# A change to a kernel

A Trainium2 kernel in raw Bass. Each change is traced through the code before it is run; then its result is given, and at the end why.

## The inputs

From the reference program:

~~~python
D_MODEL = 1024
BATCH = 1
SEQ = 1024
DEPTH = 1
RWKV_HEADS = 8
RWKV_HEAD_DIM = 64
RWKV_DIM = RWKV_HEADS * RWKV_HEAD_DIM
DECAY_LORA = 64
ICLR_LORA = 64
GATE_LORA = 128
RWKV_GN_EPS = 64e-5
FOX_HEADS = 8
FOX_HEAD_DIM = 64
FOX_DIM = FOX_HEADS * FOX_HEAD_DIM
Q_BLOCK = 128
SSM_HEADS = 16
SSM_HEAD_DIM = 64
SSM_DIM = SSM_HEADS * SSM_HEAD_DIM
SSM_GROUPS = 2
SSM_STATE = 128
CONV_WIDTH = 4
SSD_CHUNK = 128
SSM_CONV_DIM = SSM_DIM + 2 * SSM_GROUPS * SSM_STATE
NORM_EPS = 1e-5
N_BRANCHES = 3
RWKV_COLS = 3 * RWKV_DIM + DECAY_LORA + ICLR_LORA + GATE_LORA
FOX_COLS = 3 * FOX_DIM + FOX_HEADS
SSM_COLS = SSM_DIM + SSM_CONV_DIM + SSM_HEADS
GATE_COLS = N_BRANCHES * D_MODEL
OFF_FOX = RWKV_COLS
OFF_SSM = OFF_FOX + FOX_COLS
OFF_GATE = OFF_SSM + SSM_COLS
IN_COLS = OFF_GATE + GATE_COLS
N_EXPERTS = 32
N_EXPERT_GROUPS = 4
EXPERTS_PER_GROUP = N_EXPERTS // N_EXPERT_GROUPS
TOP_K = 2
D_EXPERT = 512
DISPATCH_BLOCK = 128
DEEPNORM_ALPHA = (2 * DEPTH) ** 0.25
~~~

The reference program's inputs, by name, type and shape:

~~~text
x: float32 [1, 1024, 1024]
w_in: float32 [1, 1024, 8984]
rwkv_mu: float32 [1, 1792]
rwkv_w0: float32 [1, 512]
rwkv_w_up: float32 [1, 64, 512]
rwkv_a0: float32 [1, 512]
rwkv_a_up: float32 [1, 64, 512]
rwkv_g_up: float32 [1, 128, 512]
rwkv_k_k: float32 [1, 512]
rwkv_k_a: float32 [1, 512]
rwkv_r_k: float32 [1, 512]
rwkv_gn_g: float32 [1, 512]
rwkv_gn_b: float32 [1, 512]
fox_f_bias: float32 [1, 8]
ssm_conv_w: float32 [1, 4, 1536]
ssm_conv_b: float32 [1, 1536]
ssm_dt_bias: float32 [1, 16]
ssm_a_log: float32 [1, 16]
ssm_d: float32 [1, 16]
ssm_norm_g: float32 [1, 1024]
gate_bias: float32 [1, 3, 1024]
w_br_rwkv: float32 [1, 512, 1024]
w_br_fox: float32 [1, 512, 1024]
w_br_ssm: float32 [1, 1024, 1024]
w_out: float32 [1, 1024, 1024]
ln1_g: float32 [1, 1024]
ln1_b: float32 [1, 1024]
router_w: float32 [1024, 32]
router_bias: float32 [32]
exp_w_gate: float32 [1, 32, 1024, 512]
exp_w_up: float32 [1, 32, 1024, 512]
exp_w_down: float32 [1, 32, 512, 1024]
ln2_g: float32 [1, 1024]
ln2_b: float32 [1, 1024]
~~~

## The kernel

This version passes the check below. Parts that the changes do not touch are left out, as marked.

~~~python
from contextlib import ExitStack
import numpy as np
import concourse.bass as bass
from concourse import mybir
F32 = mybir.dt.float32
F32R = mybir.dt.float32r
BF16 = mybir.dt.bfloat16
I32 = mybir.dt.int32
U32 = mybir.dt.uint32
ALU = mybir.AluOpType
ACT = mybir.ActivationFunctionType
AX = mybir.AxisListType
P = 128
D = 1024
T = 1024
KD = D // P
NT = T // P
HALF = 512
RH, HD = 8, 64
# ... lines 20 to 25 left out
E, EG, EPG = 32, 4, 8
DE = 512
FF = DE // P
OVER = 15
# ... lines 30 to 79 left out
    def __init__(self, eng, sem, per_round=0):
        self.eng, self.sem, self.n, self.base, self.per_round = eng, sem, 0, 0, per_round
# ... lines 82 to 90 left out
class Space:
# ... lines 92 to 103 left out
    def sb(self, name, shape, dt=F32):
        return self.ctx.enter_context(self.nc.sbuf_tensor(f"{self.stage}_sb_{name}", shape, dt))
    def ps(self, name, shape, dt=F32):
        return self.ctx.enter_context(self.nc.psum_tensor(f"{self.stage}_ps_{name}", shape, dt))
    def sem(self, name):
        self.sems.append(self.nc.alloc_semaphore(f"{self.stage}_{name}"))
        return self.sems[-1]
# ... lines 111 to 117 left out
def mat(k, name, n=P, at=0):
    m, at = (k.rwkv_mats, at - RWKV_MATS) if MATS[name] >= RWKV_MATS else (k.mats, at)
    return m[:, MATS[name] + at:MATS[name] + at + n]
# ... lines 121 to 127 left out
def project_parts(nc, out, w, x, halves=(0, 1)):
    for half in halves:
# ... lines 130 to 142 left out
        self.high, self.low = [k.next_high, s.sb("w_high", [P, KD, P], F32R)], [k.next_low, s.sb("w_low", [P, KD, P], F32R)]
        self.loaded, self.rounded, self.ready, self.stood = (s.sem(n) for n in (
            "w_loaded", "w_rounded", "w_ready", "w_stood"))
        self.used = used
# ... lines 147 to 166 left out
        self.high, self.low = [k.next_high, s.sb("w_high", [P, KD, P], F32R)], [k.next_low, s.sb("w_low", [P, KD, P], F32R)]
        self.loaded, self.rounded, self.ready, self.stood = (s.sem(n) for n in (
            "w_loaded", "w_rounded", "w_ready", "w_stood"))
        self.used = used
# ... lines 171 to 194 left out
        self.high, self.low = ([t[:, b * self.HK:(b + 1) * self.HK, :] for b in range(2)] for t in (k.next_high, k.next_low))
        self.loaded, self.rounded, self.ready, self.stood = (s.sem(n) for n in (
            "w_loaded", "w_rounded", "w_ready", "w_stood"))
        self.used = used
# ... lines 199 to 212 left out
def rwkv_inputs(nc, k):
    with Space(nc, "ri") as s:
# ... lines 215 to 227 left out
        ps_x, ps_t = s.ps("x", [P, 2, HALF]), s.ps("t", [P, 2, HALF])
# ... lines 229 to 245 left out
        x_in, first_in = [s.sem(f"x_in{c}") for c in range(KD)], [s.sem(f"first_in{n}") for n in range(6)]
# ... lines 247 to 411 left out
                        last = nc.tensor.transpose(by_chunk(out)[:, c, :], src(c), mat(k, "ident"))
# ... lines 413 to 727 left out
def rwkv_chunks(nc, k):
    with Space(nc, "rc") as s:
# ... lines 730 to 736 left out
        x, xt = ([k.room[:, 5 + 2 * n + b, :].rearrange("p (h t) -> p h t", h=RH) for b in range(2)] for n in range(2))
# ... lines 738 to 742 left out
        ps_g = s.ps("g", [P, 2, HALF])
        ps_l = [s.ps(f"l{n}", [P, HALF]) for n in range(2)]
        ps_p, ps_y = s.ps("p", [P, HALF]), s.ps("y", [P, HALF])
        loaded, x_in = ([s.sem(f"{n}{b}") for b in range(2)] for n in ("loaded", "x_in"))
        prod, masked = ([s.sem(f"{n}{o}") for o in range(2)] for n in ("prod", "masked"))
        used, gate_kept, gate_out = (s.sem(n) for n in ("used", "gate_kept", "gate_out"))
# ... lines 749 to 1081 left out
def rwkv_merge(nc, k):
    with Space(nc, "ro") as s:
# ... lines 1084 to 1087 left out
        high_o, low_o = (s.sb(f"{n}_o", [P, RT, T], F32R) for n in ("high", "low"))
        w_b = s.sb("w_b", [P, RT, P])
        high_b, low_b = ([s.sb(f"{m}_b{b}", [P, RT, P], F32R) for b in range(2)] for m in ("high", "low"))
# ... lines 1091 to 1094 left out
        ps_v, ps_g = (s.ps(n, [P, 2, HALF]) for n in "vg")
# ... lines 1096 to 1286 left out
        qk_high, qk_low = ([s.sb(f"qk_{n}{b}", [P, T], F32R) for b in range(2)] for n in ("high", "low"))
        c_high, c_low = (s.sb(f"c_{n}", [FH, T], F32R) for n in ("high", "low"))
# ... lines 1289 to 1294 left out
        ps = [s.ps(f"t{b}", [P, 2, HALF]) for b in range(2)]
# ... lines 1296 to 1437 left out
                v.tensor_copy(last_row[:, :], mat(k, "ident")[:, P - 1:P].to_broadcast([P, P])).then_inc(row_ready, 1)
# ... lines 1439 to 1566 left out
                        t = nc.tensor.transpose(ps_u[:, j, :], p_short[:, j * P:(j + 1) * P], mat(k, "ident"))
# ... lines 1568 to 1573 left out
                        t = nc.tensor.transpose(ps_t[:, j, :], p_long[:, j * P:(j + 1) * P], mat(k, "ident"))
# ... lines 1575 to 1578 left out
                        t = nc.tensor.transpose(ps_t[:, j, :], p_long[:, j * P:(j + 1) * P], mat(k, "ident"))
# ... lines 1580 to 1617 left out
                        m = nc.tensor.transpose(ps_t[:, (i % 2) * 4 + t, :], o[:, i, t * P:(t + 1) * P], mat(k, "ident"))
# ... lines 1619 to 1682 left out
                v.tensor_copy(eye[:, :], mat(k, "ident")).then_inc(consts, 1)
                v.tensor_scalar(far[:, :], mat(k, "before"), NEG, None, ALU.mult).then_inc(consts, 1)
# ... lines 1685 to 1731 left out
        ps = [s.ps(f"t{b}", [P, 2, HALF]) for b in range(2)]
# ... lines 1733 to 1765 left out
                        m = nc.tensor.transpose(ps_t[:, c, :], out[b][:, c * P:(c + 1) * P], mat(k, "ident"))
# ... lines 1767 to 1873 left out
def ssm_mix(nc, k):
    PAIRS, PER = SH // 2, ST // SG
    with Space(nc, "sm") as s:
# ... lines 1877 to 1884 left out
        ps_y, ps_f, ps_d = (s.ps(n, [P, NT, P]) for n in ("y", "f", "d"))
# ... lines 1886 to 2168 left out
def merge_branch(nc, k, n, made):
    n_c, at, o = RT, n * RT, k.mixer_oT
    with Space(nc, f"mg{n}") as s:
        w_b = s.sb("w_b", [P, RT, P])
        high_b, low_b = ([s.sb(f"{m}_b{b}", [P, RT, P], F32R) for b in range(2)] for m in ("high", "low"))
# ... lines 2174 to 2176 left out
        ps_g = [s.ps(f"g{b}", [P, 2, HALF]) for b in range(2)]
# ... lines 2178 to 2195 left out
        with s.block() as block:
# ... lines 2197 to 2227 left out
            def _(pe):
                pe.sem_inc(g_done, 2)
                pe.sem_inc(b_done, 2)
                for r in range(KD // 2):
                    for b in range(2):
                        i = 2 * r + b
                        if i < n_own:
                            pe.wait_ge(g_ready, i + 1)
                            w.project(nc, k, ps_g[b], i, b).then_inc(g_done, 1)
# ... lines 2237 to 2269 left out
            def _(dve):
                dve.sem_inc(termed, 2)
                dve.sem_inc(merged, 2)
                for c in range(n_c):
                    dve.wait_ge(o_rounded, c + 1)
                    nc.vector.tensor_tensor(low_o[c], o[:, c, :], high_o[c], ALU.subtract).then_inc(o_ready, 1)
# ... lines 2276 to 2296 left out
def merge_ssm(nc, k):
    gates = [k.mixer_oT[:, c, :] for c in range(RT)] + [k.ssm[:, ST + c, :] for c in range(NCONV - ST)]
    with Space(nc, "mg2") as s:
        term = [k.ssm_zs, k.ssm_acc]
        banks = [s.ps(f"g{b}", [P, 2, HALF]) for b in range(4)]
        ps = banks[2:] + banks[:2]
        (used, gate_kept, o_rounded, o_ready, termed, summed, before_in) = (s.sem(m) for m in (
# ... lines 2304 to 2318 left out
        with s.block() as block:
# ... lines 2320 to 2338 left out
            def _(pool):
# ... lines 2340 to 2343 left out
                nc.gpsimd.tensor_copy(k.first_high, k.merged[:, :, 0:P]).then_inc(first_rounded, 1)
            @block.tensor
            def _(pe):
                pe.sem_inc(used, 2)
                for t in range(n_own):
# ... lines 2349 to 2352 left out
                    if t == n_own - 1:
# ... lines 2354 to 2358 left out
                        m.then_inc(used, 1)
                    else:
                        w.project(nc, k, ps[t % 4], t, t % 2).then_inc(used, 1)
# ... lines 2362 to 2368 left out
                for i in range(KD):
# ... lines 2370 to 2384 left out
                    last.then_inc(used, 1)
            @block.scalar
            def _(act):
# ... lines 2388 to 2399 left out
                for i in range(n_own):
                    act.wait_ge(used, i + 3)
                    nc.scalar.activation(gates[i], flat(ps[i % 4]), ACT.Sigmoid, bias=col(k, "gate_bias", 2 * KD + i)
                                         ).then_inc(gate_kept, 1)
                    if i == n_own - 2:
                        act.wait_ge(half_left, 1)
                        act.wait_ge(normed, PER)
                        for half in range(2):
                            if half == 1:
                                act.wait_ge(used, n_own + 2)
# ... lines 2410 to 2418 left out
            def _(dve):
# ... lines 2420 to 2432 left out
                for half in range(2):
                    for c in range(ST):
                        dve.wait_ge(o_rounded, half * ST + c + 1)
                        nc.vector.tensor_tensor(k.x_low[:, c, tokens[half]], k.ssm[:, c, tokens[half]],
                                                k.x_high[:, c, tokens[half]], ALU.subtract).then_inc(o_ready, 1)
                dve.wait_ge(before_in, 16)
                for i in range(KD - 1):
# ... lines 2440 to 2444 left out
                    dve.wait_ge(used, n_own + i + 3)
# ... lines 2446 to 2450 left out
                    if i == 2:
                        dve.wait_ge(first_w_rounded, 1)
                        nc.vector.tensor_tensor(k.first_w_low, k.w_out_raw[0], k.first_w_high, ALU.subtract).then_inc(first_w_ready, 1)
# ... lines 2454 to 2456 left out
                for half, ready in ((0, (half_done, 1)), (1, (used, n_own + KD + 2))):
# ... lines 2458 to 2463 left out
                    if half == 0:
# ... lines 2465 to 2467 left out
                        nc.vector.tensor_tensor(k.first_low, k.merged[:, :, 0:P], k.first_high, ALU.subtract).then_inc(first_ready, 1)
                dve.wait_ge(last_summed, 2)
                dve.wait_ge(first_ready, 1)
def layer_norm(nc, dve, link, r, out, ln, mv, stats, sd, halves, stood, aggregated, wait_root):
    v = nc.vector
    link(v.bn_stats(stats[:, 0, :], r[:, 0:HALF]))
    v.bn_stats(stats[:, 1, :], r[:, HALF:D]).then_inc(halves, 1)
    wait_apart(dve, halves, aggregated[2], stood)
# ... lines 2476 to 2481 left out
def choose_experts(nc, k, link, bias, grids, rows, lo, hi):
# ... lines 2483 to 2486 left out
    def first_of_max(values, index, n, width, one_hot, value):
# ... lines 2488 to 2492 left out
        link(tt(one_hot, index, first[:, 0:n].unsqueeze(2).to_broadcast(shape), ALU.is_equal))
# ... lines 2494 to 2497 left out
    link(tt(sel, k.aff[:, lo:hi, :], bias[:, :].unsqueeze(1).to_broadcast([P, n_t, E]), ALU.add))
# ... lines 2499 to 2503 left out
    of_group = g_one.unsqueeze(2).to_broadcast([P, n_t * EG, EPG])
    link(tt(by_group(oh1), by_group(oh1), of_group, ALU.mult))
    link(tt(by_group(oh2), by_group(oh2), of_group, ALU.mult))
EARLY = NT - 2
UNUSED = 2 * T
def out_project(nc, k):
    with Space(nc, "op") as s:
# ... lines 2511 to 2513 left out
        high, low = ([first, s.sb(f"{n}1", [P, KD, P], F32R)] for n, first in (("high", k.first_high), ("low", k.first_low)))
        r = [s.sb(f"r{b}", [P, D]) for b in range(2)]
        x1 = [s.sb(f"x1{b}", [P, D]) for b in range(2)]
        ln = s.sb("ln", [P, 2, D])
        w_r = s.sb("w_r", [P, KD, E])
        xt = [s.sb(f"xt{b}", [P, KD, P]) for b in range(2)]
        b_r = s.sb("b_r", [P, E])
        stats, mv, sd, eps = s.sb("stats", [P, 2, 6]), s.sb("mv", [P, 2]), s.sb("sd", [P, 1]), s.sb("eps", [P, 1])
# ... lines 2522 to 2537 stand in the diff
        x_in = [s.sem(f"x_in{b}") for b in range(2)]
        stored = [s.sem(f"stored{b}") for b in range(2)]
        w_in = k.w_out_in
        w_rounded, w_ready, high_ready, low_ready = (s.sem(n) for n in ("w_rounded", "w_ready", "high_ready", "low_ready"))
        (ln_in, router_in, projected, mixed, aggregated, root_done, x1_ready, turned, turn_copied,
         logits_done, logits_copied, aff_ready, eps_set, last, halves, stood) = (s.sem(n) for n in (
             "ln_in", "router_in", "projected", "mixed", "aggregated", "root_done", "x1_ready", "turned",
             "turn_copied", "logits_done", "logits_copied", "aff_ready", "eps_set", "last",
             "halves", "stood"))
# ... lines 2547 to 2552 left out
        with s.block() as block:
            @block.sync
            def _(sp):
# ... lines 2556 to 2561 left out
                def load(t, b):
                    sp.dma_start(r[b][:, :], x_rows[bass.ds(t, 1)].rearrange("a p d -> (a p) d")).then_inc(x_in[b], 16)
# ... lines 2564 to 2582 left out
            def _(pool):
                def round_off(t, b):
                    pool.wait_ge(projected, t + 1)
                    nc.gpsimd.tensor_copy(high[b][:, :, :], k.merged[:, :, bass.ts(t, P)]).then_inc(high_ready, 1)
# ... lines 2587 to 2593 left out
                nc.gpsimd.memset(again[:, ::EARLY], 0.0).then_inc(again_set, 1)
                for j in range(2):
                    nc.gpsimd.tensor_scalar(token[:, j], mat(k, "slot0", NT), mat(k, "row0", 1), float(j * T - UNUSED),
                                            ALU.add, ALU.add).then_inc(tokens_set, 1)
                pool.wait_ge(counted_up, 2)
                nc.gpsimd.tensor_copy(k.early_count, by_tile[1][:, EARLY - 1, :]).then_inc(tokens_set, 1)
                pool.wait_ge(tokens_set, 2)
                nc.gpsimd.tensor_copy(k.late_token.rearrange("p (j n) -> p j n", j=2), token[:, :, EARLY:NT]).then_inc(tokens_set, 1)
                for j, oh in enumerate(k.chosen):
# ... lines 2603 to 2613 stand in the diff
                mm = nc.tensor.matmul
                pe.sem_inc(projected, 2)
                def part(b, h, d):
                    at = slice(h * HALF, (h + 1) * HALF)
                    return times(nc, ps[b][:, h, :], (high[b][:, d, :], low[b][:, d, :]),
# ... lines 2619 to 2627 left out
                def mix(t, b, halves=(0, 1)):
                    if halves[0] == 0:
                        pe.wait_ge(low_ready, t + 1)
                        pe.wait_ge(mixed, t + 1)
                    for h in halves:
                        for d in range(KD):
                            m = part(b, h, d)
                    if halves[-1] == 1:
# ... lines 2636 to 2638 left out
                def turn(t, b):
                    pe.wait_ge(x1_ready, t + 3)
                    pe.wait_ge(turn_copied, t + 2)
                    for c in range(KD):
                        m = nc.tensor.transpose(ps_t[:, c, :], x1[b][:, c * P:(c + 1) * P], mat(k, "ident"))
# ... lines 2644 to 2668 left out
                ps_rank = ps[0][:, 0, 0:EARLY * E].rearrange("p (n e) -> p n e", e=E)
                pe.wait_ge(counted_up, 1)
                mm(ps_rank, mat(k, "before"), by_tile[0], start=True, stop=False)
                pe.wait_ge(counted_up, 3)
                mm(ps_rank, mat(k, "ones"), by_tile[2], start=False, stop=True).then_inc(early_ranked, 1)
                for n in range(IDLE_PRODUCTS):
                    mm(ps[0][:, 1, :], high[1][:, n % KD, :], w_high[n % 4][:, 0, 0:HALF], start=True, stop=True)
                t, b = NT - 1, 1
                pe.wait_ge(turn_copied, t + 2)
                for h, ready, done in ((0, (half_x1, 1), half_turned), (1, (x1_ready, t + 3), turned)):
                    pe.wait_ge(*ready)
                    for c in range(h * KD // 2, (h + 1) * KD // 2):
                        m = nc.tensor.transpose(ps_t[:, c, :], x1[b][:, c * P:(c + 1) * P], mat(k, "ident"))
                    m.then_inc(done, 1)
                pe.wait_ge(logits_copied, t + 1)
                for h, ready in ((0, (half_copied, 1)), (1, (turn_copied, t + 3))):
                    pe.wait_ge(*ready)
                    for c in range(h * KD // 2, (h + 1) * KD // 2):
                        m = mm(ps_l[b][:, 0:E], xt[b][:, c, :], w_r[:, c, :], start=(c == 0), stop=(c == KD - 1))
                m.then_inc(logits_done, 1)
# ... lines 2689 to 2695 stand in the diff
                m.then_inc(early_slots, 1)
            @block.scalar
            def _(act):
                act.sem_inc(turn_copied, 2)
                act.sem_inc(logits_copied, 2)
# ... lines 2701 to 2708 left out
                def out_of_psum(t, b):
                    act.wait_ge(turned, t + 3)
                    act.wait_ge(logits_done, t + 1)
                    nc.scalar.copy(xt[b][:, :, :], ps_t[:, :, :]).then_inc(turn_copied, 1)
# ... lines 2713 to 2742 left out
                nc.scalar.copy(xt[1][:, 0:KD // 2, :], ps_t[:, 0:KD // 2, :]).then_inc(half_copied, 1)
                act.wait_ge(turned, NT + 2)
                nc.scalar.copy(xt[1][:, KD // 2:KD, :], ps_t[:, KD // 2:KD, :]).then_inc(turn_copied, 1)
                affinity(NT - 1, 1)
                act.wait_ge(early_slots, 1)
                nc.scalar.copy(k.early_slots, ps_l[0][:, 0:E]).then_inc(slots_kept, 1)
                act.wait_ge(aff_ready, 3)
                act.wait_ge(table_in, 2)
                act.wait_ge(slots_kept, 1)
            @block.vector
            def _(dve):
# ... lines 2754 to 2758 left out
                def rest(t, b):
                    dve.wait_ge(high_ready, t + 1)
                    dve.wait_ge(projected, t + 1)
                    v.tensor_tensor(low[b][:, :, :], k.merged[:, :, bass.ts(t, P)], high[b][:, :, :], ALU.subtract
                                    ).then_inc(low_ready, 1)
                dve.sem_inc(low_ready, 1)
                for n in range(1, KD // 2):
# ... lines 2766 to 2769 left out
                    v.tensor_tensor(w_low[n], w_raw[n], w_high[n], ALU.subtract).then_inc(w_ready, 1)
                dve.wait_ge(ln_in, 32)
                def norm(t, b):
                    link = Chain(dve, last)
                    link.base = t * 3
                    dve.wait_ge(x_in[b], (t - b) * 8 + 16)
# ... lines 2776 to 2795 left out
                dve.wait_ge(x_in[b], (t - b) * 8 + 16)
# ... lines 2797 to 2799 left out
                v.tensor_tensor(by_tile[0], k.chosen[0][:, 0:EARLY, :], k.chosen[1][:, 0:EARLY, :], ALU.add).then_inc(counted_up, 1)
# ... lines 2801 to 2806 left out
                v.tensor_tensor(before[:, :], upto[:, :], both[:, :], ALU.subtract).then_inc(counted_up, 1)
                picking(v.tensor_tensor_scan(iota[:, :], mat(k, "ones"), mat(k, "ones"), -1.0, ALU.mult, ALU.add))
# ... lines 2809 to 2812 left out
                v.bn_stats(stats[:, 1, :], r[b][:, ends[1]]).then_inc(halves, 1)
                dve.wait_ge(halves, t + 1)
# ... lines 2815 to 2817 left out
                for h in range(2):
                    v.scalar_tensor_tensor(r[b][:, ends[h]], r[b][:, ends[h]], mv[:, 0:1], ln[:, 0, ends[h]], ALU.subtract, ALU.mult
# ... lines 2820 to 2826 left out
                    v.scalar_tensor_tensor(x1[b][:, ends[h]], r[b][:, ends[h]], sd[:, :], ln[:, 1, ends[h]], ALU.mult, ALU.add
                                           ).then_inc(done, 1)
                dve.wait_ge(early_ranked, 1)
                for j, oh in enumerate(k.chosen):
                    v.tensor_tensor(eq[:, :, :], ps[0][:, 0, 0:EARLY * E].rearrange("p (n e) -> p n e", e=E), oh[:, 0:EARLY, :],
                                    ALU.mult).then_inc(rank_ready, 1)
# ... lines 2833 to 2838 stand in the diff
def route(nc, k):
    with Space(nc, "rt") as s:
        LATE = NT - EARLY
        eq, both = s.sb("eq", [P, LATE, E]), s.sb("both", [P, LATE, E])
        filled = s.sb("filled", [P, E, NT - 1])
        over, one_e = s.sb("over", [P, E]), s.sb("one_e", [P, E])
        fold = s.sb("fold", [P, E])
        rank, iota = s.sb("rank", [P, 2, LATE]), s.sb("iota", [P, P])
        at_place, in_block = s.sb("at_place", [P, 2, LATE, P], F32R), s.sb("in_block", [P, 2, LATE, E], F32R)
# ... lines 2848 to 2854 stand in the diff
        with s.block() as block:
            @block.vector
            def _(dve):
                v, link = nc.vector, Chain(dve, last)
                tt, ts = v.tensor_tensor, v.tensor_scalar
                tt(both[:, :, :], k.chosen[0][:, EARLY:NT, :], k.chosen[1][:, EARLY:NT, :], ALU.add).then_inc(picked, 1)
                link(v.tensor_tensor_scan(iota[:, :], mat(k, "ones"), mat(k, "ones"), -1.0, ALU.mult, ALU.add))
                dve.wait_ge(ranked, 1)
                for j, oh in enumerate(k.chosen):
                    link(tt(eq[:, :, :], ps_rank, oh[:, EARLY:NT, :], ALU.mult))
                    link(v.tensor_reduce(rank[:, j], eq[:, :, :], AX.X, ALU.add))
                    tt(at_place[:, j], iota[:, :].unsqueeze(1).to_broadcast([P, LATE, P]),
                       rank[:, j].unsqueeze(2).to_broadcast([P, LATE, P]), ALU.is_equal).then_inc(listed, 1)
                dve.wait_ge(counted, 1)
                more = [P, E, NT - 1]
                link(tt(filled[:, :, :], ps_count[:, 0:E].unsqueeze(2).to_broadcast(more),
                        mat(k, "slot0", NT - 1, 1).unsqueeze(1).to_broadcast(more), ALU.is_gt))
# ... lines 2872 to 2875 left out
                listed_rows = ps_slots[:, 0:E]
                link(ts(fold[:, :], listed_rows, float(T - UNUSED), float(-T), ALU.is_ge, ALU.mult))
                v.scalar_tensor_tensor(k.slot_token[:, 0:E], listed_rows, float(UNUSED), fold[:, :], ALU.add, ALU.add
                                       ).then_inc(tokens_ready, 1)
                ts(k.slot_row[:, 0:E], listed_rows, float(UNUSED), None, ALU.add).then_inc(done, 1)
                dve.wait_ge(tokens_ready, 1)
                dve.wait_ge(done, 1)
# ... lines 2883 to 2889 stand in the diff
                mm(ps_rank[:, 1, :], mat(k, "ones"), both[:, 0, :], start=False, stop=True).then_inc(ranked, 1)
# ... lines 2891 to 2898 stand in the diff
                    for n in range(LATE):
                        m = mm(ps_slots[:, 0:E], at_place[:, j, n, :], in_block[:, j, n, :], start=False,
                               stop=(n + j == LATE))
                m.then_inc(slots_done, 1)
            @block.gpsimd
            def _(pool):
                for j, oh in enumerate(k.chosen):
                    nc.gpsimd.tensor_tensor(in_block[:, j], oh[:, EARLY:NT, :],
                                            late_token[:, j].unsqueeze(2).to_broadcast([P, LATE, E]), ALU.mult).then_inc(blocked, 1)
                for b in range(2):
                    nc.gpsimd.memset(k.xb[b][:, :], 0.0).then_inc(cleared, 1)
# ... lines 2910 to 2914 left out
            def _(act):
                for h in range(2):
                    load_expert(act, k, 0, 2, h)
                for h in range(2):
                    act.wait_ge(k.landing[0][h], 16)
                    nc.scalar.copy(part_half(k.high[0], h), part_half(k.landed[0], h)).then_inc(high_done, 1)
                act.wait_ge(high_done, 2)
LAST_DOWN, X1_LANDED = 0, (1, 2)
PART = KD * DE // 2
def gather(pool, k, e, b):
    pool.indirect_dma_start(k.xb[b][:, :], None, k.x1_d, bass.IndirectOffsetOnAxis(ap=k.slot_token[:, e:e + 1], axis=0),
                            bounds_check=T - 1, oob_is_err=False).then_inc(k.x_in[b], 16)
# ... lines 2927 to 2933 left out
def experts(nc, k):
    with Space(nc, "ex") as s:
        high, low = k.high, [s.sb(f"low{n}", [P, KD * DE], F32R) for n in range(3)]
        xb = k.xb
        gate, h = s.sb("gate", [P, DE]), s.sb("h", [P, DE])
        xt = [[s.sb(f"xt{b}{i}", [P, KD, P], F32R) for i in range(2)] for b in range(2)]
        ht = [s.sb(f"ht{i}", [P, FF, P], F32R) for i in range(2)]
        y = [s.sb(f"y{b}", [P, D]) for b in range(2)]
        ps_x, ps_y = s.ps("x", [P, KD, P]), s.ps("y", [P, 2, HALF])
        ps_g, ps_u, ps_h = s.ps("g", [P, DE]), s.ps("u", [P, DE]), s.ps("h", [P, FF, P])
        x_in, y_out = k.x_in, k.y_out
        high_ready, low_ready = ([s.sem(f"{n}{i}") for i in range(3)] for n in ("high_ready", "low_ready"))
        picked = [s.sb(f"picked{n}", [P, NT, E]) for n in range(2)]
# ... lines 2947 to 2953 stand in the diff
                               "h_low_ready", "y_kept"))
        last_h_high, last_h_ready, last_done, last_kept, y_free = (s.sem(n) for n in (
            "last_h_high", "last_h_ready", "last_done", "last_kept", "y_free"))
        last_ht = [xt[0][n][:, 0:FF, :] for n in range(2)]
        def pairs(eng, body, lo=0, hi=E // 2, first=0):
# ... lines 2959 to 2961 left out
        with s.block() as block:
            @block.sync
            def _(sp):
                def load(e, part):
                    for h in range(2):
                        sp.wait_ge(low_ready[part], 2 * e - 1 + h)
# ... lines 2968 to 2974 left out
                for h in range(2):
                    sp.wait_ge(low_ready[0], 2 * E - 1 + h)
                    load_expert(sp, k, E - 1, 2, h, LAST_DOWN)
                for n, to in enumerate(X1_LANDED):
                    sp.wait_ge(low_ready[to], 2 * (E, E - 1)[n])
# ... lines 2980 to 2983 left out
                sp.wait_ge(low_ready[LAST_DOWN], 2 * E + 2)
# ... lines 2985 to 2987 left out
            def _(pool):
# ... lines 2989 to 3000 left out
                for e in range(2, E):
                    pool.wait_ge(x_turned, e + 1)
# ... lines 3003 to 3008 left out
            def _(pe):
                pe.sem_inc(x_turned, 2)
                for sem in used:
                    pe.sem_inc(sem, 1)
                def product(e, b, part, ps, lhs, c, rhs_at, n_c):
                    rhs = (high[part][:, rhs_at:rhs_at + HALF], low[part][:, rhs_at:rhs_at + HALF])
                    return times(nc, ps, (lhs[0][:, c, :], lhs[1][:, c, :]), rhs, c == 0, c == n_c - 1)
                def turn_x(e, b):
                    pe.wait_ge(x_in[b], (e - b) * 8 + 16)
                    pe.wait_ge(x_low_ready, e + 1)
                    for c in range(KD):
                        m = nc.tensor.transpose(ps_x[:, c, :], xb[b][:, c::KD], mat(k, "ident"))
                    m.then_inc(x_turned, 1)
                def gate_or_up(e, b, part):
                    ps, read = ((ps_g, silu_done), (ps_u, h_ready))[part]
                    pe.wait_ge(x_low_ready, e + 2)
                    pe.wait_ge(read, e + 1)
                    for c in range(KD):
                        if c % (KD // 2) == 0:
                            pe.wait_ge(low_ready[part], 2 * e + 1 + c // (KD // 2))
                        m = product(e, b, part, ps[:, :], xt[b], c, c * DE, KD)
                    m.then_inc(used[part], 1)
                def gate_up(e, b):
                    for part in range(2):
                        gate_or_up(e, b, part)
                def turn_h(e, b):
                    pe.wait_ge(h_ready, e + 2)
                    pe.wait_ge(h_low_ready, e + 1)
                    for c in range(FF):
                        m = nc.tensor.transpose(ps_h[:, c, :], h[:, c::FF], mat(k, "ident"))
                    m.then_inc(h_turned, 1)
                def down(e, b):
                    pe.wait_ge(h_low_ready, e + 2)
                    pe.wait_ge(y_kept, e + 1)
                    for half in range(2):
                        for c in range(FF):
                            if half == 0 and c % (FF // 2) == 0:
                                pe.wait_ge(low_ready[2], 2 * e + 1 + c // (FF // 2))
                            m = product(e, b, 2, ps_y[:, half, :], ht, c, c * D + half * HALF, FF)
# ... lines 3048 to 3055 stand in the diff
                turn_h(0, 0)
                def body(e, b, more=True):
                    gate_up(e, b)
                    down(e - 1, 1 - b)
                    if more:
                        turn_x(e + 2, b)
# ... lines 3062 to 3066 left out
                pe.wait_ge(low_ready[2], 2 * (E - 1))
                pe.wait_ge(h_low_ready, E)
                pe.wait_ge(y_kept, E - 1)
                for half in range(2):
                    for c in range(FF):
                        m = product(E - 2, 0, 2, ps_y[:, half, :], ht, c, c * D + half * HALF, FF)
                    if half == 0:
                        turn_h(E - 1, 1)
                m.then_inc(used[2], 1)
                pe.wait_ge(low_ready[LAST_DOWN], 2 * E + 2)
                pe.wait_ge(last_h_ready, 1)
                for half, ps in ((0, ps_g), (1, ps_u)):
                    for c in range(FF):
                        m = product(E - 1, 1, LAST_DOWN, ps[:, :], last_ht, c, c * D + half * HALF, FF)
                    m.then_inc(last_done, 1)
            @block.scalar
            def _(act):
                act.sem_inc(silu_done, 1)
                act.sem_inc(y_kept, 1)
                def high_x(e, b):
                    act.wait_ge(x_turned, e + 3)
                    if not (isinstance(e, int) and e < 2):
                        act.wait_ge(used[1], e)
                    nc.scalar.copy(xt[b][0][:, :, :], ps_x[:, :, :]).then_inc(x_high_ready, 1)
                def high_w(e, b, part):
                    act.wait_ge(used[part], e + 1)
                    for h in range(2):
                        act.wait_ge(k.landing[part][h], e * 16 + 16)
                        nc.scalar.copy(part_half(high[part], h), part_half(k.landed[part], h)).then_inc(high_ready[part], 1)
                def silu(e):
                    act.wait_ge(used[0], e + 2)
                    act.wait_ge(h_ready, e + 1)
                    nc.scalar.activation(gate[:, :], ps_g[:, :], ACT.Silu).then_inc(silu_done, 1)
                def high_h(e):
                    act.wait_ge(h_turned, e + 1)
                    act.wait_ge(used[2], e + 1)
                    nc.scalar.copy(ht[0][:, :, :], ps_h[:, :, :]).then_inc(h_high_ready, 1)
                def keep_y(e, b):
                    act.wait_ge(used[2], e + 2)
                    act.wait_ge(y_free, e + 1)
                    nc.scalar.copy(y[b][:, :], ps_y[:, :, :].rearrange("p a b -> p (a b)")).then_inc(y_kept, 1)
                act.sem_inc(high_ready[0], 2)
                def high_first(part):
                    for h in range(2):
# ... lines 3111 to 3117 stand in the diff
                high_w(1, 1, 0)
                high_w(1, 1, 1)
                high_x(2, 0)
                high_h(0)
                def body(e, b, more=True):
# ... lines 3123 to 3127 left out
                    if more:
                        high_x(e + 2, b)
# ... lines 3130 to 3136 left out
                act.wait_ge(used[1], E + 1)
# ... lines 3138 to 3143 left out
            def _(dve):
                dve.sem_inc(h_ready, 1)
                dve.sem_inc(h_low_ready, 1)
                dve.sem_inc(x_low_ready, 1)
                def low_x(e, b):
                    dve.wait_ge(x_high_ready, e + 1)
                    nc.vector.tensor_tensor(xt[b][1][:, :, :], ps_x[:, :, :], xt[b][0][:, :, :], ALU.subtract
                                            ).then_inc(x_low_ready, 1)
                def low_w(e, b, part):
                    for half in range(2):
                        dve.wait_ge(high_ready[part], 2 * e + 1 + half)
                        nc.vector.tensor_tensor(part_half(low[part], half), part_half(k.landed[part], half),
                                                part_half(high[part], half), ALU.subtract).then_inc(low_ready[part], 1)
                def times_up(e):
                    dve.wait_ge(silu_done, e + 2)
                    dve.wait_ge(used[1], e + 2)
                    if not (isinstance(e, int) and e == 0):
                        dve.wait_ge(h_turned, e)
                    nc.vector.tensor_tensor(h[:, :], gate[:, :], ps_u[:, :], ALU.mult).then_inc(h_ready, 1)
                def low_h(e):
                    dve.wait_ge(h_high_ready, e + 1)
# ... lines 3165 to 3171 stand in the diff
                times_up(0)
                low_w(0, 0, 2)
                low_w(1, 1, 1)
                low_x(2, 0)
                low_h(0)
                def body(e, b, more=True):
# ... lines 3178 to 3181 left out
                    if more:
                        low_x(e + 2, b)
# ... lines 3184 to 3190 left out
                nc.vector.tensor_tensor(last_ht[1], ps_h[:, :, :], last_ht[0], ALU.subtract).then_inc(last_h_ready, 1)
# ... lines 3192 to 3213 left out
                nc.vector.tensor_copy(y[1][:, 0:HALF], ps_g[:, :]).then_inc(last_kept, 1)
def overflow_experts(nc, k):
    with Space(nc, "ov") as s:
        w_g, w_u, w_d = s.sb("w_g", [P, KD, DE]), s.sb("w_u", [P, KD, DE]), s.sb("w_d", [P, FF, D])
        xb, idx, row, w_idx = k.xb[0], s.sb("idx", [P, 1], U32), s.sb("row", [P, 1], U32), s.sb("w_idx", [P, 1], U32)
        xt, gate, h, ht = s.sb("xt", [P, KD, P]), s.sb("gate", [P, DE]), s.sb("h", [P, DE]), s.sb("ht", [P, FF, P])
        y = s.sb("y", [P, D])
        ps_x, ps_y = s.ps("x", [P, KD, P]), s.ps("y", [P, 2, HALF])
        ps_g, ps_u, ps_h = s.ps("g", [P, DE]), s.ps("u", [P, DE]), s.ps("h", [P, FF, P])
        (idx_ready, loaded, x_turned, x_copied, gu_done, silu_done, h_ready, h_turned, h_copied, d_done, y_kept, stored,
         idx_stood) = (
            s.sem(n) for n in ("idx_ready", "loaded", "x_turned", "x_copied", "gu_done", "silu_done", "h_ready", "h_turned",
# ... lines 3226 to 3229 left out
        both, upto, before, again = (s.sb(n, [P, E * NT]) for n in ("both", "upto", "before", "again"))
        by_tile = [t[:, :].rearrange("p (e n) -> p n e", n=NT) for t in (both, upto, before)]
        over, over_slot = s.sb("over", [P, E]), s.sb("over_slot", [P, E])
        N_OVER = N_LISTED - E
        token, fold, iota = s.sb("token", [P, 2, NT]), s.sb("fold", [P, OVER]), s.sb("iota", [P, P])
        dest, dest_u = s.sb("dest", [P, NT, 2]), s.sb("dest_u", [P, NT, 2], U32)
        place, in_slot = s.sb("place", [P, NT, 2]), s.sb("in_slot", [P, NT, 2], U32)
        at_place, of_block = s.sb("at_place", [P, 2, NT, P], F32R), s.sb("of_block", [P, 2, NT, N_OVER])
        in_block = s.sb("in_block", [P, 2, NT, N_OVER], F32R)
        ps_rank, ps_count, ps_slots = ps_g[:, 0:NT * E].rearrange("p (n e) -> p n e", e=E), ps_u, ps_x
# ... lines 3240 to 3253 left out
        with s.block() as block:
# ... lines 3255 to 3276 left out
            def _(pe):
                mm = nc.tensor.matmul
                def body(j):
                    pe.wait_ge(loaded, 64 * j + 64)
                    for c in range(KD):
                        m = nc.tensor.transpose(ps_x[:, c, :], xb[:, c::KD], mat(k, "ident"))
                    m.then_inc(x_turned, 1)
# ... lines 3284 to 3290 left out
                        m = nc.tensor.transpose(ps_h[:, c, :], h[:, c::FF], mat(k, "ident"))
# ... lines 3292 to 3301 left out
                    mm(ps_rank, mat(k, "before"), by_tile[0], start=True, stop=False)
# ... lines 3303 to 3312 left out
            def _(act):
                def body(j):
                    act.wait_ge(x_turned, j + 1)
                    nc.scalar.copy(xt[:, :, :], ps_x[:, :, :]).then_inc(x_copied, 1)
                    act.wait_ge(gu_done, 2 * j + 1)
                    nc.scalar.activation(gate[:, :], ps_g[:, :], ACT.Silu).then_inc(silu_done, 1)
                blocks(act, body)
            @block.vector
            def _(dve):
                def body(j):
# ... lines 3323 to 3328 left out
                    nc.vector.tensor_copy(y[:, :], ps_y[:, :, :].rearrange("p a b -> p (a b)")).then_inc(y_kept, 1)
                def list_over():
# ... lines 3331 to 3342 left out
                    tt(before[:, :], upto[:, :], both[:, :], ALU.subtract).then_inc(picked, 1)
# ... lines 3344 to 3365 left out
                    for j in range(2):
# ... lines 3367 to 3370 left out
                        tt(at_place[:, j], iota[:, :].unsqueeze(1).to_broadcast([P, NT, P]),
                           place[:, :, j:j + 1].to_broadcast([P, NT, P]), ALU.is_equal).then_inc(listed, 1)
# ... lines 3373 to 3380 left out
def combine(nc, k):
    with Space(nc, "cb") as s:
# ... lines 3383 to 3390 left out
        ps = [s.ps(f"t{b}", [P, 2, HALF]) for b in range(2)]
# ... lines 3392 to 3396 left out
        IDLE_PRODUCTS = 12
# ... lines 3398 to 3513 left out
def trunk(nc, aps, stages=None):
    k = Trunk(aps)
    Space.held = []
    with ExitStack() as ctx:
        def sb(name, shape, dt=F32):
            return ctx.enter_context(nc.sbuf_tensor(name, shape, dt))
        k.mats = sb("mats", [P, RWKV_MATS])
# ... lines 3521 to 3529 left out
        room = early.enter_context(nc.sbuf_tensor("room", [P, NCONV - SG, T], F32))
# ... lines 3531 to 3546 left out
        with ExitStack() as mixers:
            def mixer_sb(name, shape, dt=F32):
                return mixers.enter_context(nc.sbuf_tensor(name, shape, dt))
            landing.enter_context(nc.sbuf_tensor("right_gap", [P, GAP], F32, side="right"))
# ... lines 3551 to 3556 left out
            with ExitStack() as rwkv:
                k.gate_out = rwkv.enter_context(nc.semaphore("gate_out"))
# ... lines 3559 to 3578 left out
            def over_ssm(name, shape, dt=F32):
                return early.enter_context(nc.sbuf_tensor(name, shape, dt, side="right"))[:, :, :]
# ... lines 3581 to 3587 left out
        k.early_slots, k.early_count, k.late_token = (k.cols[:, E * n:E * n + size] for n, size in ((1, E), (2, E), (3, 4)))
        k.landing = [[landing.enter_context(nc.semaphore(f"landing{n}{h}")) for h in range(2)] for n in range(3)]
        run(out_project)
        early.close()
        with landing:
            k.xb = [landing.enter_context(nc.sbuf_tensor(f"xb{n}", [P, D], F32)) for n in range(2)]
            k.landed.append(landing.enter_context(nc.sbuf_tensor("landed2", [P, KD * DE], F32)))
            k.high = [landing.enter_context(nc.sbuf_tensor(f"high{n}", [P, KD * DE], F32R)) for n in range(3)]
            k.y_out = [landing.enter_context(nc.semaphore(f"y_out{b}")) for b in range(2)]
            k.x_in = [landing.enter_context(nc.semaphore(f"x_in{b}")) for b in range(2)]
# ... lines 3598 to 3649 left out
~~~

## The check

Each version is built for the chip and then run in the instruction-level simulator with its race detector on. The run must end, and the outputs must be finite and agree with the reference within bounds. A version can fail by a data race, a semaphore race, a deadlock, NaN or inf, wrong values, a read of memory that it has not written, or a refusal by the build. The simulator fills memory that was never written with NaN and refuses most reads of bytes that still belong to an earlier tile.

## Change 1, to the kernel above

~~~diff
--- before.py
+++ after.py
@@ -2522,16 +2522,16 @@
         warm, table_in = s.sb("warm", [P, 1]), s.sem("table_in")
         grids = [s.sb(n, [P, NT, E]) for n in ("idx_of", "cand")]
         rows = [s.sb(n, [P, NT * EG]) for n in ("best", "first", "second", "g_one", "g_best")]
-        picks, IDLE_PRODUCTS = s.sem("picks"), 14
+        picks, IDLE_PRODUCTS = s.sem("picks"), 5
         both, upto, before, again = (s.sb(n, [P, E * EARLY]) for n in ("both", "upto", "before", "again"))
         by_tile = [t[:, :].rearrange("p (e n) -> p n e", n=EARLY) for t in (both, upto, before)]
         eq, rank, iota = s.sb("eq", [P, EARLY, E]), s.sb("rank", [P, 2, EARLY]), s.sb("iota", [P, P])
         token = s.sb("token", [P, 2, NT])
         in_block, at_place = s.sb("in_block", [P, 2, EARLY, E], F32R), s.sb("at_place", [P, 2, EARLY, P], F32R)
         (half_projected, half_mixed, half_x1, half_turned, half_copied, half_scaled, again_set, counted_up, early_ranked, rank_ready,
-         tokens_set, blocked, placed, early_slots, slots_kept) = (s.sem(n) for n in (
+         tokens_set, blocked, placed, first_placed, early_slots, slots_kept) = (s.sem(n) for n in (
              "half_projected", "half_mixed", "half_x1", "half_turned", "half_copied", "half_scaled", "again_set", "counted_up",
-             "early_ranked", "rank_ready", "tokens_set", "blocked", "placed", "early_slots", "slots_kept"))
+             "early_ranked", "rank_ready", "tokens_set", "blocked", "placed", "first_placed", "early_slots", "slots_kept"))
         ps = [s.ps(f"t{b}", [P, 2, HALF]) for b in range(2)]
         ps_t = s.ps("turn", [P, KD, P])
         ps_l = [s.ps(f"l{b}", [P, HALF]) for b in range(2)]
@@ -2603,11 +2603,10 @@
                     nc.gpsimd.tensor_tensor(in_block[:, j], oh[:, 0:EARLY, :],
                                             token[:, j, 0:EARLY].unsqueeze(2).to_broadcast([P, EARLY, E]), ALU.mult
                                             ).then_inc(blocked, 1)
-                for j in range(2):
-                    pool.wait_ge(rank_ready, 2 * j + 2)
-                    for n in range(EARLY):
-                        nc.gpsimd.tensor_scalar(at_place[:, j, n, :], iota[:, :], rank[:, j, n:n + 1], None, ALU.is_equal
-                                                ).then_inc(placed, 1)
+                pool.wait_ge(rank_ready, 4)
+                for n in range(EARLY):
+                    nc.gpsimd.tensor_scalar(at_place[:, 1, n, :], iota[:, :], rank[:, 1, n:n + 1], None, ALU.is_equal
+                                            ).then_inc(placed, 1)
                 pool.wait_ge(tokens_set, 4)
             @block.tensor
             def _(pe):
@@ -2689,7 +2688,7 @@
                 pe.wait_ge(aff_ready, 2)
                 pe.wait_ge(blocked, 2)
                 for j in range(2):
-                    pe.wait_ge(placed, (j + 1) * EARLY)
+                    pe.wait_ge(*((first_placed, 1), (placed, EARLY))[j])
                     for n in range(EARLY):
                         m = mm(ps_l[0][:, 0:E], at_place[:, j, n, :], in_block[:, j, n, :], start=(n + j == 0),
                                stop=(n + j == EARLY))
@@ -2833,6 +2832,8 @@
                     dve.wait_ge(rank_ready, 2 * j + 1)
                     v.tensor_reduce(rank[:, j], eq[:, :, :], AX.X, ALU.add).then_inc(rank_ready, 1)
                     dve.wait_ge(rank_ready, 2 * j + 2)
+                v.tensor_tensor(at_place[:, 0], iota[:, :].unsqueeze(1).to_broadcast([P, EARLY, P]),
+                                rank[:, 0].unsqueeze(2).to_broadcast([P, EARLY, P]), ALU.is_equal).then_inc(first_placed, 1)
                 dve.wait_ge(half_x1, 1)
                 dve.wait_ge(aff_ready, 3)
                 choose_experts(nc, k, picking, b_r, grids, rows, EARLY, NT)
@@ -2848,7 +2849,6 @@
         late_token = k.late_token.rearrange("p (j n) -> p j n", j=2)
         ps_rank, ps_count, ps_slots = s.ps("rank", [P, HALF]), s.ps("count", [P, HALF]), s.ps("slots", [P, HALF])
         ps_rank = ps_rank[:, 0:LATE * E].rearrange("p (n e) -> p n e", e=E)
-        ps_idle, IDLE_PRODUCTS = s.ps("idle", [P, HALF]), 2
         (last, picked, counted, ranked, listed, slots_done, high_done, done, cleared, blocked, tokens_ready) = (s.sem(n) for n in (
             "last", "picked", "counted", "ranked", "listed", "slots_done", "high_done", "done", "cleared", "blocked",
             "tokens_ready"))
@@ -2883,7 +2883,6 @@
             @block.tensor
             def _(pe):
                 mm = nc.tensor.matmul
-                mm(ps_slots[:, 0:E], mat(k, "ident"), k.early_slots, start=True, stop=False)
                 mm(ps_rank, mat(k, "ones"), k.early_count.unsqueeze(1).to_broadcast([P, LATE, E]), start=True, stop=False)
                 pe.wait_ge(picked, 1)
                 mm(ps_rank, mat(k, "before"), both[:, :, :], start=False, stop=False)
@@ -2891,8 +2890,7 @@
                 mm(ps_count[:, 0:E], mat(k, "ones"), k.early_count, start=True, stop=False)
                 mm(ps_count[:, 0:E], mat(k, "ones"), both[:, 0, :], start=False, stop=False)
                 mm(ps_count[:, 0:E], mat(k, "ones"), both[:, 1, :], start=False, stop=True).then_inc(counted, 1)
-                for n in range(IDLE_PRODUCTS):
-                    mm(ps_idle[:, :], mat(k, "ident"), k.mats[:, 0:HALF], start=True, stop=True)
+                mm(ps_slots[:, 0:E], mat(k, "ident"), k.early_slots, start=True, stop=False)
                 pe.wait_ge(blocked, 2)
                 for j in range(2):
                     pe.wait_ge(listed, j + 1)
@@ -2947,7 +2945,9 @@
         of_choice, both = [s.sb(f"of_choice{n}", [P, NT]) for n in range(2)], s.sb("both", [P, NT])
         affinity, summed, shared, over_last = (s.sem(n) for n in ("affinity", "summed", "shared", "over_last"))
         ended, block_expert, over_row = s.sb("ended", [P, 16, E]), s.sb("block_expert", [P, 16]), s.sb("over_row", [P, 16])
-        IDLE_AT_HEAD = 8
+        IDLE_AT_HEAD, IDLE_BEFORE_GATE = 8, 6
+        first_turned, first_high, first_low = (s.sem(n) for n in ("first_turned", "first_high", "first_low"))
+        halves = [slice(n * KD // 2, (n + 1) * KD // 2) for n in range(2)]
         used = [s.sem(f"used{i}") for i in range(3)]
         (x_turned, x_high_ready, x_low_ready, silu_done, h_ready, h_turned, h_high_ready, h_low_ready, y_kept) = (
             s.sem(n) for n in ("x_turned", "x_high_ready", "x_low_ready", "silu_done", "h_ready", "h_turned", "h_high_ready",
@@ -3048,8 +3048,19 @@
                     m.then_inc(used[2], 1)
                 for n in range(IDLE_AT_HEAD):
                     nc.tensor.matmul(ps_y[:, n % 2, :], high[0][:, 0:P], high[0][:, 0:HALF], start=True, stop=True)
-                turn_x(0, 0)
-                gate_or_up(0, 0, 0)
+                pe.wait_ge(x_in[0], 16)
+                for half in range(2):
+                    for c in range(half * KD // 2, (half + 1) * KD // 2):
+                        m = nc.tensor.transpose(ps_x[:, c, :], xb[0][:, c::KD], mat(k, "ident"))
+                    m.then_inc((first_turned, x_turned)[half], 1)
+                for n in range(IDLE_BEFORE_GATE):
+                    nc.tensor.matmul(ps_y[:, n % 2, :], high[0][:, 0:P], high[0][:, 0:HALF], start=True, stop=True)
+                for c in range(KD):
+                    if c % (KD // 2) == 0:
+                        pe.wait_ge(*((first_low, 1), (x_low_ready, 2))[c // (KD // 2)])
+                        pe.wait_ge(low_ready[0], 1 + c // (KD // 2))
+                    m = product(0, 0, 0, ps_g[:, :], xt[0], c, c * DE, KD)
+                m.then_inc(used[0], 1)
                 turn_x(1, 1)
                 gate_or_up(0, 0, 1)
                 turn_x(2, 0)
@@ -3111,7 +3122,9 @@
                         act.wait_ge(k.landing[part][h], 16)
                         nc.scalar.copy(part_half(high[part], h), part_half(k.landed[part], h)).then_inc(high_ready[part], 1)
                 high_first(1)
-                high_x(0, 0)
+                for n, half in enumerate(halves):
+                    act.wait_ge(*((first_turned, 1), (x_turned, 3))[n])
+                    nc.scalar.copy(xt[0][0][:, half, :], ps_x[:, half, :]).then_inc((first_high, x_high_ready)[n], 1)
                 high_first(2)
                 silu(0)
                 high_x(1, 1)
@@ -3165,7 +3178,10 @@
                     nc.vector.tensor_tensor(ht[1][:, :, :], ps_h[:, :, :], ht[0][:, :, :], ALU.subtract
                                             ).then_inc(h_low_ready, 1)
                 low_w(0, 0, 0)
-                low_x(0, 0)
+                for n, half in enumerate(halves):
+                    dve.wait_ge((first_high, x_high_ready)[n], 1)
+                    nc.vector.tensor_tensor(xt[0][1][:, half, :], ps_x[:, half, :], xt[0][0][:, half, :], ALU.subtract
+                                            ).then_inc((first_low, x_low_ready)[n], 1)
                 low_w(0, 0, 1)
                 low_x(1, 1)
                 low_w(1, 1, 0)
~~~

### Trace

1. Inventory, in the diff's order.
- `out_project`: `IDLE_PRODUCTS` goes from 14 to 5, and semaphore `first_placed` is added.
- Pool now builds only `at_place[:, 1]`, after `rank_ready` 4.
- PE waits `first_placed` 1 and then `placed` EARLY.
- DVE builds `at_place[:, 0]` in one `tensor_tensor`.
- `route`: `ps_idle` and its products go, and the `early_slots` matmul moves after the three `ps_count` matmuls.
- `experts`: `IDLE_BEFORE_GATE`, three semaphores and `halves` are added.
- PE writes out expert 0's turn and gate in halves, with six idle products into `ps_y` between them.
- ACT copies and DVE subtracts `xt[0]` in halves.

2. Names and counts in `out_project`. The targets run `blocked, placed, first_placed, early_slots, slots_kept` and the strings run in the same order, so no semaphore is swapped. EARLY is 8 - 2 = 6. Pool raises `placed` six times in all. The old second wait of 12 would never be met now, but the new pair `((first_placed, 1), (placed, EARLY))[j]` asks 1 and then 6. The printed lines hold no other wait on `placed`.

3. Does `at_place[:, 0]` on DVE read settled data? `rank[:, 0]` comes from the reduce that raises `rank_ready` to 2, and DVE executes `dve.wait_ge(rank_ready, 2 * j + 2)` for j = 0 (2) and j = 1 (4) before the new op. The same-engine read-after-write therefore has its semaphore, which the Trainium skill's VectorE page requires despite the drain. `iota` is written by `picking(v.tensor_tensor_scan(...))` much earlier. The body of the chain class is left out, so its wait is not printed, but many DVE instructions and semaphore waits on this engine lie between: `halves`, `rank_ready` 1 to 4. The old Pool reads of `iota` hung on that same DVE history, having no wait of their own but `rank_ready`.

4. Is the operand form legal? The output is [P, 6, 128] F32R in SBUF; the inputs are `iota` broadcast over the middle dim and `rank[:, 0]` broadcast over the last, both SBUF from partition 0. `route` prints the same shape of instruction with F32R output and `ALU.is_equal`. The bytes are one value per element, 0 or 1, the same as Pool's compare produced.

5. Do DVE and Pool touch the same bytes? DVE writes index 0 of dim 1, Pool writes index 1; they are disjoint. Pool waits `rank_ready` 4 and reads `rank[:, 1]`. PE reads `at_place[:, 0]` after `first_placed` 1 and `at_place[:, 1]` after `placed` 6. `eq` for j = 1 is rewritten only after `rank_ready` 2. Both sides of `at_place` are ordered.

6. Could the move close a cycle? DVE issues the new op before `half_x1` and `aff_ready` 3, and it needs only `rank_ready`, raised by DVE itself after `early_ranked`. PE raises `early_ranked` before its idle products and long before its `first_placed` wait. No cycle arises. Fewer idle products into `ps[0][:, 1, :]` take away writes only; PE's next wait, `turn_copied`, does not depend on their number.

7. `route`, the moved start. `mm(ps_slots[:, 0:E], mat(k, "ident"), k.early_slots, start=True, stop=False)` now stands just before `pe.wait_ge(blocked, 2)`, still ahead of every `start=False` matmul to `ps_slots`. Does its start flag clear another open group? `ps_rank`, `ps_count` and `ps_slots` are each [P, HALF] fp32, 2048 bytes, one bank each, and the PSUM page gives the zero region as that one bank. The last matmul has n + j = 2 = LATE only at n = 1, j = 1, so `stop` falls there, as before. DVE reads the `ps_rank` and `ps_count` banks meanwhile, which are other banks.

8. Could `k.early_slots` be overwritten before its later read? It is columns 32 to 63 of `k.cols`. The printed route writers touch `both`, `iota`, `eq`, `rank`, `at_place`, `filled`, `slot_token`, `slot_row`, `in_block`, `xb` and `high`. Lines 2872 to 2875 are left out, and what they write is not shown. The removed `ps_idle` has no other printed reader, and no wait counted its products.

9. `experts`, turn of expert 0. `turn_x(0, 0)` waited `x_in[0]` at (0 - 0) * 8 + 16 = 16 and `x_low_ready` at 1; the latter is met by DVE's initial `sem_inc`. The new code keeps 16 and drops the second, which protected nothing since `ps_x` has no reader yet in this stage. Transposes c = 0..3 raise `first_turned` to 1; c = 4..7 raise `x_turned` from 2 to 3. Pool's refill of `xb[0]` for e = 2 waits `x_turned` 3, which comes with the last of the eight transposes; matmuls complete in program order by the TensorE page.

10. Does PE writing half 1 collide with ACT or DVE reading half 0? `ps_x` is 8 * 128 * 4 = 4096 bytes a partition: two banks. c = 0..3 fill exactly 2048 bytes, bank one; c = 4..7 fill bank two. ACT reads bank one after `first_turned` and bank two after `x_turned` 3. DVE reads bank one after `first_high` 1 and bank two after `x_high_ready` 1. When DVE is in bank one, ACT may be in bank two. No pair shares a bank unordered.

11. Counts downstream. ACT raises `x_high_ready` once, to 1, by the second half, so `high_x(1, 1)` makes it 2 as `low_x(1, 1)` wants. DVE raises `x_low_ready` from 1 to 2 by the second half. `turn_x(1, 1)` waits 2 before overwriting `ps_x`; that follows both DVE reads and, through `first_high` and `x_high_ready`, both ACT reads. The semaphores `first_*` each get one increment and are asked for 1.

12. Gate of expert 0. c = 0 waits `first_low` 1 and `low_ready[0]` 1; c = 4 waits `x_low_ready` 2 and `low_ready[0]` 2. Products 0..3 read only half 0 of `xt[0][0]` and `xt[0][1]`; both halves were produced before `first_low`, the high part through DVE's wait on `first_high`. The dropped `silu_done` 1 was ACT's initial increment and `ps_g` is unread before. `product(0, 0, 0, ps_g[:, :], xt[0], c, c * DE, KD)` fits the signature, and `used[0]` reaches 2 for `silu(0)` and `high_w(1, 1, 0)`.

13. The six idle products write `ps_y` and read `high[0]`, like the eight at the head. `high[0]` was filled in `route` under `act.wait_ge(high_done, 2)`, and its next write waits `used[0]` 2, after them in PE order. `ps_y` is next written by `down(0)` with start from PE, and ACT reads it only after `used[2]`.

14. Order of progress: ACT does `high_first(1)`, then half copies waiting PE's transposes; DVE does `low_w(0, 0, 0)`, met by ACT's `sem_inc(high_ready[0], 2)`, then the halves; PE waits on those. Nothing PE owes to them lies behind the gate. `halves` is a new local of `experts`; slices 0:4 and 4:8.

15. Weighing: no fault was found. The riskiest new access is ACT and DVE reading `ps_x` half 0 while PE transposes half 1, closed by the exact bank split and `first_turned`. What remains open is the left-out lines 2872 to 2875 and the semaphore total. The forecast is a pass.

Verdict before the run: it passes the check (chance of passing: 91 in 100).

### Result

The version passed the check. It also gave the right result on a Trainium2 chip.

## Why change 1 passed

A near version failed with a data race:

~~~text
RaceCondition: Single-core race (core 0)
WRITE(xb0) without proper synchronization with prior op READ(xb0) which is PE instruction #8692, but this WRITE is only synchronized with PE instructions through #8683. The current op is SDMA packets on SWDGE queue 0 (qPoolDynamic) engines 0,1,2,3,4,5,6,7,8,9,10,11,12,13,14,15 (#3 on engine 0).
Prior Instruction I-14837 :  PE Matmult wait:S[x_in0]>=16 out=[dt.float32@ex_ps_x_set:[[1024, 128], [1, 128]]] in=[dt.float32@mats_set:[[784, 128], [1, 128]], dt.float32@xb0_set:[[1024, 128], [8, 128]]] start_tensor_calc=True stop_tensor_calc=True is_transpose=True tile_size=(128, 128) tile_position=(0, 0) 
[cut]
~~~

From that version to this one:

~~~diff
--- before.py
+++ after.py
@@ -3053,11 +3053,10 @@
                     for c in range(half * KD // 2, (half + 1) * KD // 2):
                         m = nc.tensor.transpose(ps_x[:, c, :], xb[0][:, c::KD], mat(k, "ident"))
-                    m.then_inc(first_turned, 1)
-                pe.sem_inc(x_turned, 1)
+                    m.then_inc((first_turned, x_turned)[half], 1)
                 for n in range(IDLE_BEFORE_GATE):
                     nc.tensor.matmul(ps_y[:, n % 2, :], high[0][:, 0:P], high[0][:, 0:HALF], start=True, stop=True)
                 for c in range(KD):
                     if c % (KD // 2) == 0:
-                        pe.wait_ge(first_low, c // (KD // 2) + 1)
+                        pe.wait_ge(*((first_low, 1), (x_low_ready, 2))[c // (KD // 2)])
                         pe.wait_ge(low_ready[0], 1 + c // (KD // 2))
                     m = product(0, 0, 0, ps_g[:, :], xt[0], c, c * DE, KD)
@@ -3125,7 +3124,6 @@
                 high_first(1)
                 for n, half in enumerate(halves):
-                    act.wait_ge(first_turned, n + 1)
-                    nc.scalar.copy(xt[0][0][:, half, :], ps_x[:, half, :]).then_inc(first_high, 1)
-                act.sem_inc(x_high_ready, 1)
+                    act.wait_ge(*((first_turned, 1), (x_turned, 3))[n])
+                    nc.scalar.copy(xt[0][0][:, half, :], ps_x[:, half, :]).then_inc((first_high, x_high_ready)[n], 1)
                 high_first(2)
                 silu(0)
@@ -3182,9 +3180,7 @@
                 low_w(0, 0, 0)
                 for n, half in enumerate(halves):
-                    dve.wait_ge(first_high, n + 1)
+                    dve.wait_ge((first_high, x_high_ready)[n], 1)
                     nc.vector.tensor_tensor(xt[0][1][:, half, :], ps_x[:, half, :], xt[0][0][:, half, :], ALU.subtract
-                                            ).then_inc(first_low, 1)
-                dve.wait_ge(first_low, 2)
-                dve.sem_inc(x_low_ready, 1)
+                                            ).then_inc((first_low, x_low_ready)[n], 1)
                 low_w(0, 0, 1)
                 low_x(1, 1)
~~~

The place easiest to break is the refill of `xb[0]` for expert 2, which Pool issues after `pool.wait_ge(x_turned, e + 1)`, that is 3. `x_turned` starts at 2, so this single step to 3 is all that stands between the gather's write and PE's eight transposes of `xb[0][:, c::KD]`. In this version `m.then_inc((first_turned, x_turned)[half], 1)` puts that step on the last transpose of the second half, so it fires when that transpose completes, and matmuls complete in program order.

The near version raised both halves on `first_turned` and then ran a free-standing `pe.sem_inc(x_turned, 1)`. The rule is the PSUM page's: a sequencer instruction waits only for earlier instructions to be dispatched, so its increment is no completion signal. The message agrees: the SWDGE write of `xb0` is ordered with PE only through #8683, while the reading transpose is #8692. The gap likely covers the eight idle products of `IDLE_AT_HEAD`, with #8692 the first transpose, since it carries the `x_in0` wait.

`act.sem_inc(x_high_ready, 1)` had the same form, but the message does not name it. DVE's `dve.wait_ge(first_low, 2)` stood before its own `sem_inc`.

The trace in hindsight. The forecast was right. Step 9 decided it: it ties the refill's wait of 3 to the last of the eight transposes and cites in-order completion. It gives the rise from 2 to 3 without dwelling on the increment being attached to the transpose, the very point the near version breaks. Step 11's counts recount correctly: `x_high_ready` 1 then 2, `x_low_ready` 1 then 2. Step 10's split also holds: 4 × 128 × 4 = 2048 bytes, one bank per half. Step 8's list of the printed writers in `route` is incomplete: it leaves out `fold`, a tensor of its own, and the loads that `load_expert` starts; the pass shows that its conclusion holds. Step 3 rested on the unprinted chain class for `iota`, and step 8 on left-out lines in `route`; the pass on the simulator and the right result on the chip settle both for this version, along with the open semaphore total.

To carry over. When a handoff is split into halves, check that each semaphore that frees a buffer is not raised by a separate `sem_inc` behind the last engine instruction that reads it with no wait on that instruction or explicit drain between, and that the count reached still matches the waiter on the other queue.
